# A change to a kernel

A Trainium2 kernel in raw Bass for eight cores. Each change is traced through the code before it is run; then its result is given, and at the end why.

## The inputs

From the reference program:

~~~python
D_MODEL = 1024
BATCH = 1
SEQ = 512
DEPTH = 1
DEC_BATCH = 8
DEC_SEQ = 1
PAST_LEN = 512
PAGE_SIZE = 128
HEAD_DIM = 64
HEADS_PER_GROUP = 4
DIL_GROUPS = ((128, 1), (512, 4), (2048, 16))
N_ATT_GROUPS = len(DIL_GROUPS)
ATT_WIDTH = N_ATT_GROUPS * HEADS_PER_GROUP * HEAD_DIM
ATT_OUT = HEADS_PER_GROUP * HEAD_DIM
QBLOCK = 128
POOL_WINDOWS = (2, 4, 8, 16)
N_POOL_GROUPS = len(POOL_WINDOWS)
POOL_WIDTH = D_MODEL // 2
POOL_GROUP = POOL_WIDTH // N_POOL_GROUPS
POOL_BUF = max(POOL_WINDOWS) - 1
SSM_WIDTH = D_MODEL // 2
SSM_GROUP_CH = 16
SSM_GROUPS = SSM_WIDTH // SSM_GROUP_CH
SSM_STATE = 64
N_BRANCH = 3
IN_COLS = 3 * ATT_WIDTH + POOL_WIDTH + SSM_WIDTH + N_BRANCH * D_MODEL
SPLIT_POINTS = (ATT_WIDTH, 2 * ATT_WIDTH, 3 * ATT_WIDTH,
                3 * ATT_WIDTH + POOL_WIDTH, 3 * ATT_WIDTH + POOL_WIDTH + SSM_WIDTH)
D_FF = ((8 * D_MODEL + 3 * 256 - 1) // (3 * 256)) * 256
ALPHA = (2 * DEPTH) ** 0.25
BETA = (8 * DEPTH) ** -0.25
LN_EPS = 1e-5
~~~

The reference program's inputs, by name, type and shape, before any split over the cores:

~~~text
x_prompt: float32 [1, 512, 1024]
x_sample: float32 [8, 1, 1024]
cache_k_w128: float32 [1, 8, 128, 4, 64]
cache_v_w128: float32 [1, 8, 128, 4, 64]
cache_k_w512: float32 [1, 8, 512, 4, 64]
cache_v_w512: float32 [1, 8, 512, 4, 64]
cache_k_w2048: float32 [1, 8, 512, 4, 64]
cache_v_w2048: float32 [1, 8, 512, 4, 64]
state_pool: float32 [1, 8, 15, 512]
state_ssm_re: float32 [1, 8, 32, 64]
state_ssm_im: float32 [1, 8, 32, 64]
w_in: float32 [1, 1024, 6400]
pool_w: float32 [1, 4, 128, 128]
pool_scale: float32 [1, 512]
ssm_lambda_re: float32 [1, 32, 64]
ssm_lambda_im: float32 [1, 32, 64]
ssm_b_re: float32 [1, 32, 64, 16]
ssm_b_im: float32 [1, 32, 64, 16]
ssm_c_re: float32 [1, 32, 16, 64]
ssm_c_im: float32 [1, 32, 16, 64]
ssm_d: float32 [1, 512]
ssm_log_step: float32 [1, 32]
ssm_w_glu: float32 [1, 512, 512]
w_br_att: float32 [1, 256, 1024]
w_br_pool: float32 [1, 512, 1024]
w_br_ssm: float32 [1, 512, 1024]
w_out: float32 [1, 1024, 1024]
ln1_g: float32 [1, 1024]
ln1_b: float32 [1, 1024]
ffn_w_gate: float32 [1, 1024, 2816]
ffn_w_up: float32 [1, 1024, 2816]
ffn_w_down: float32 [1, 2816, 1024]
ln2_g: float32 [1, 1024]
ln2_b: float32 [1, 1024]
~~~

## The kernel

This version passes the check below. Parts that the changes do not touch are left out, as marked.

~~~python
import math
from contextlib import ExitStack
import numpy as np
import concourse.bass as bass
from concourse import mybir
F32 = mybir.dt.float32
I32 = mybir.dt.int32
ALU = mybir.AluOpType
ACT = mybir.ActivationFunctionType
AX = mybir.AxisListType
P = 128
CORES = 8
D = 1024
SEQ, DEC = 512, 8
KD = D // P
FF = 2816
KF = FF // P
N_GROUPS, HEADS, E = 3, 4, 64
# ... lines 19 to 22 left out
PBUF = 15
MIX = 512
ATT = N_GROUPS * HEADS * E
COL_K, COL_V, COL_POOL, COL_SSM, COL_GATE = ATT, 2 * ATT, 3 * ATT, 3 * ATT + MIX, 3 * ATT + 2 * MIX
CH = 8
OWN = SEQ // CH
T = OWN + 1
# ... lines 30 to 35 left out
BIG = 1e30
ROUND = 1.5 * 2.0 ** 23
SLOPE = [[2.0 ** (-8.0 * (HEADS * g + h + 1) / 12) for h in range(HEADS)] for g in range(N_GROUPS)]
KEYS = SEQ + 2 * OWN + OWN
HALF_COLS, QUART = D // 2, D // 4
WIDE = HALF_COLS + QUART
PAIRS = 16
DKEYS = (P, P, PAST // DILATION[2])
DK = sum(DKEYS)
DCOLS = DK + N_GROUPS
TILES = 4
QUAD = P // TILES
# ... lines 48 to 50 left out
def group_table():
    win = "w_in"
    out = [(f"U{c}", KD, [(win, COL_SSM + P * c)]) for c in range(4)]
    wide = {f"{n}0{h}": [(win, c + P * h)] for n, c in (("K", COL_K), ("V", COL_V)) for h in range(2)}
    out += [("K00", KD, wide["K00"]),
            ("Q", KD, [(win, P * n) for n in range(6)]),
            ("K01", KD, wide["K01"]),
            ("K1", KD, [(win, COL_K + 256 + P * h) for h in range(2)]),
# ... lines 59 to 66 stand in the diff
        out += [(name, k, [(w, P * o) for o in range(4 if name == "GLU" else 8)])]
# ... lines 68 to 76 left out
for _name, _, _ in GROUPS:
    FIRST[_name] = sum(BLOCKS_OF[n] for n in FIRST)
N_BLOCKS = sum(BLOCKS_OF.values())
CHUNK = 16
N_CHUNKS = N_BLOCKS // CHUNK
assert N_BLOCKS % CHUNK == 0
# ... lines 83 to 91 stand in the diff
TAKEN_CHUNK, LAST_TAKEN = {}, {}
_whole = _halves = 0
for _name, _k, _panels in GROUPS:
    if _name in ROWS:
        assert FIRST[_name] % CHUNK == 0 and BLOCKS_OF[_name] % CHUNK == 0
        for _c in range(FIRST[_name] // CHUNK, (FIRST[_name] + BLOCKS_OF[_name]) // CHUNK):
# ... lines 98 to 106 stand in the diff
            for _b in range(_k):
                PANEL_OF_CHUNK[(FIRST[_name] + _j * _k + _b) // CHUNK] = (_whole, _halves)
        PANELS[_name] = (0, _halves) if _name in IN_HALVES else (_whole, 0)
VEC = {}
for _name, _n in (("ln1_g", 8), ("ln1_b", 8), ("ln2_g", 8), ("ln2_b", 8), ("pool_scale", 4), ("ssm_d", 4), ("lam_re", 16),
                  ("lam_im", 16), ("log_step", 16), ("h0_re", 16), ("h0_im", 16), ("rfix", 8)):
    _at = sum(s.stop - s.start for s in VEC.values())
    VEC[_name] = slice(_at, _at + _n)
# ... lines 115 to 130 stand in the diff
    starts = {first: count for first, count in AREAS.values()}
    for i in range(N_CHUNKS):
# ... lines 133 to 142 left out
def build(nc, io):
    ctx = ExitStack()
    with ctx:
        place = [((nc.sbuf_base + 31) // 32) * 32]
        def region(size):
            where = place[0]
            place[0] += (size + 31) // 32 * 32
            return where
        def at(name, shape, dt=F32, offset=None):
            where = region(4 * int(np.prod(shape[1:]))) if offset is None else offset
            return nc.alloc_sbuf_tensor_at(name, shape, dt, offset=where)
# ... lines 154 to 156 left out
            def at(self, name, shape, dt=F32):
                t = at(name, shape, dt, self.start + self.next)
                self.next += (4 * int(np.prod(shape[1:])) + 31) // 32 * 32
                assert self.next <= self.end, (name, self.next)
                return t
# ... lines 162 to 164 left out
            def at(self, name, shape):
                t = at(name, shape, F32, self.next)
                self.next += (4 * int(np.prod(shape[1:])) + 31) // 32 * 32
                assert self.next <= self.end, (name, self.next)
                return t
        ring_slots = [at(f"ring{n}", [P, CHUNK * P]) for n in range(RING0)]
        vec = at("vec", [P, N_VEC])
        ones = at("ones", [P, P])
        small = at("small", [P, 32])
        tg_place = region(4 * 3 * WIDE)
        tg = at("tg", [P, 3, WIDE], F32, tg_place)
        stat = at("stat", [P, 2, 6])
# ... lines 177 to 185 left out
        yp = at("yp", [P, 4, T])
# ... lines 187 to 196 left out
        dbias = at("dbias", [HEADS, DCOLS])
# ... lines 198 to 201 left out
        u_ssm = at("u_ssm", [P, 4, CH, T], F32, ring_area("u", region(4 * 4 * CH * T)))
# ... lines 203 to 206 left out
        early = Area(49312)
        ring_area("early", early.start)
        tail = Over(early.start + 4 * CHUNK * P * AREAS["early"][1], early.start + early.end)
        acc = tail.at("acc", [P, 2, 2 * HALF_COLS])
# ... lines 211 to 220 left out
        ust = [early.at(f"ust{n}", [P, 8, T]) for n in range(4)]
        vsb = early.at("vsb", [P, 4, 2 * T])
        wrot = early.at("wrot", [P, 2, 4, OWN])
        grot = early.at("grot", [P, 2, 4, OWN])
# ... lines 225 to 231 stand in the diff
        ident = at("ident", [P, P])
        q_t = at("q_t", [P, 6, T])
        att = Area(40608)
        k0, v0 = att.at("k0", [P, 2, COLS]), att.at("v0", [P, 2, COLS])
# ... lines 236 to 247 stand in the diff
        vd = att.at("vd", [P, 2, N_GROUPS])
        ptd = att.at("ptd", [P, 3, HEADS])
        late = Over(att.start, att.start + att.end)
        z, wide, m = (late.at(n, [P, WIDE]) for n in ("z", "wide", "m"))
        m_t = late.at("m_t", [P, KD, T])
        xh = late.at("xh", [P, WIDE])
        x1_t = late.at("x1_t", [P, KD, T])
        f_t = late.at("f_t", [P, KF, T])
# ... lines 256 to 259 left out
        ps = ctx.enter_context(nc.psum_tensor("ps", [P, 8, 512], F32))
        sems = {}
        def sem(name):
            if name not in sems:
                sems[name] = ctx.enter_context(nc.semaphore(name))
            return sems[name]
        panel_done, half_done = sem("panel_done"), [sem("half_done0"), sem("half_done1")]
        drained = [sem("drained0"), sem("drained1")]
        tile_done = [sem(f"tile_done{q}") for q in range(TILES)]
        def wait_tiles(engine, n):
            for q in range(TILES):
                engine.wait_ge(tile_done[q], n)
        def wait_panels(engine, count):
            whole, halves = count
            if whole:
                engine.wait_ge(panel_done, whole)
            if halves:
                for g in range(2):
                    engine.wait_ge(half_done[g], halves)
        def wait_group(engine, name):
            if name in ROWS:
# ... lines 281 to 291 stand in the diff
            engine.wait_ge(drained[slot_of(name)], INDEX[name] // 2 + 1)
        def bank(name, n=0):
            if name in PAIR:
                return ps[:, 4 + 2 * slot_of(name) + n, :]
            return ps[:, 2 * slot_of(name) + n, :]
        def narrow(name, panels, width=T, first=0):
# ... lines 298 to 304 left out
        own = x_own[:, :, 1, :]
# ... lines 306 to 312 left out
        def _(sp):
            half = CHUNK * P // 2
            def weights(i):
                turn = users[slots[i]].index(i)
                if turn:
                    before = users[slots[i]][turn - 1]
                    if before in TILED_CHUNK:
                        wait_tiles(sp, TILED_CHUNK[before])
                        if before in TAKEN_CHUNK:
                            sp.wait_ge(sem("taken_done"), TAKEN_CHUNK[before])
                    else:
                        wait_panels(sp, PANEL_OF_CHUNK[before])
                elif i == AREAS["u"][0]:
                    for ct in range(4):
                        sp.wait_ge(sem(f"stacked{ct}"), 16 * 8)
                elif i == AREAS["x"][0]:
                    wait_group(sp, "V01")
                    sp.wait_ge(sem("xbar_done"), 1)
                    sp.wait_ge(sem("own_done"), 2)
                elif i == AREAS["early"][0]:
                    sp.wait_ge(sem("h_done"), 4)
                if i == LATE_CONSTANTS:
                    for t, src in ((g2, "g2"), (b2, "b2")):
                        sp.dma_start(t[:, :], io[src]).then_inc(sem("gb_in"), 16)
                if i < N_CHUNKS - 1:
                    sp.dma_start(ring_slots[slots[i]][:, :], io["stream"][i]).then_inc(sem(f"chunk_in{slots[i]}"), 16)
# ... lines 339 to 349 stand in the diff
                    sp.dma_start(ring_slots[0][:, 0:half], io["stream"][0][:, 0:half]).then_inc(sem("first_in"), 16)
# ... lines 351 to 364 stand in the diff
            sp.wait_ge(sem("y_done"), 2)
            sp.dma_start(io["out_yd"], yout[QUAD - 1::QUAD, HALF_COLS:]).then_inc(sem("y_sent"), 16)
            sp.wait_ge(sem("y_sent"), 32)
        @block.gpsimd
        def _(pool):
            count = [0]
            tt = nc.gpsimd.tensor_tensor
            def link(ins):
                count[0] += 1
                ins.then_inc(sem("pool_seq"), 1)
                pool.wait_ge(sem("pool_seq"), count[0])
# ... lines 376 to 381 stand in the diff
            nc.gpsimd.tensor_copy(own, x[:, :, OWN0:COLS]).then_inc(sem("own_done"), 1)
            nc.gpsimd.tensor_copy(x_own[:, :, 4, :], x[:, :, OWN0:COLS]).then_inc(sem("own_done"), 1)
            pool.wait_ge(sem("ident_in"), 16)
            nc.gpsimd.tensor_scalar(eye2[:, :], ident[:, :], 2.0 * ALPHA, None, ALU.mult).then_inc(sem("eye_done"), 1)
            wait_drained(pool, "V01")
            wait_drained(pool, "KV2")
# ... lines 388 to 403 left out
        def _(pe):
            mm = nc.tensor.matmul
            def tr(out, in_):
                n = in_.partition_size()
                return nc.tensor.transpose(out, in_, ident[0:n, 0:n])
# ... lines 409 to 438 left out
            def gemm(name, blocks, panels):
                if name[0] != "U":
                    start_group(name)
                for j in range(panels):
# ... lines 443 to 458 left out
                    if name == "POOL":
                        c = T * (j % 2) + OWN
                        ins = mm(moves(name, j, 0)[0][1][:, c:c + 1], spool[:, P * j:P * j + P], sel[:, j:j + 1], start=False, stop=True,
                                 skip_group_check=True)
                    if name not in IN_HALVES:
                        ins.then_inc(panel_done, 1)
            def tiled(name):
                if name != "OUT":
                    start_group(name)
                blocks, panels = ROWS[name]
                n = P * panels
                half = n // 2
                dec = QUART
                src = {"BP": yp, "BS": ys, "BA": ya, "OUT": m_t, "DN": f_t}.get(name, x1_t if name[:2] == "FF" else own)
                seeded = name in ("OUT", "DN")
# ... lines 474 to 476 left out
                taken = TAKEN.get(name, 0)
                for i, k in enumerate(order):
                    b = FIRST[name] + i * panels
                    c = b // CHUNK
                    if b % CHUNK == 0:
# ... lines 482 to 509 stand in the diff
                            if used:
                                ins.then_inc(tile_done[q], 1)
                    for s in INSIDE.get((name, i), []):
# ... lines 513 to 523 stand in the diff
                        q = 2 * (k // 4) + g
                        mm(bank(name)[QUAD * q:QUAD * q + QUAD, P * (k % 4):P * (k % 4) + P], src[:, k, QUAD * g:QUAD * g + QUAD], eye2[:, :],
                           start=k % 4 == 0, stop=False, skip_group_check=True)
                for k in range(KD):
                    q = k // 2
# ... lines 529 to 555 stand in the diff
                    pe.wait_ge(sem("ft_done"), i - 1)
# ... lines 557 to 611 left out
                    pe.wait_ge(sem("scored"), hc)
# ... lines 613 to 629 left out
                pe.wait_ge(sem("scored"), 2)
# ... lines 631 to 720 left out
        def _(act):
            A = nc.scalar.activation
            def load(dst, src, name):
                act.dma_start(dst, src).then_inc(sem(name), 16)
# ... lines 725 to 729 left out
            load(bb[:, :, :, :], io["b"], "b_in")
# ... lines 731 to 737 stand in the diff
                    load(same[:, :, :], io["same"], "same_in")
# ... lines 739 to 750 stand in the diff
                if name[0] == "U":
# ... lines 752 to 756 left out
                    A(u_own[:, n, :], bank(name, 1)[:, OWN0 - SPLIT:COLS - SPLIT], ACT.Copy).then_inc(done, 1)
                elif name[:2] in ("K0", "V0"):
                    dst, n = {"K": k0, "V": v0}[name[0]], int(name[-1])
                    A(dst[:, n, 0:SPLIT], bank(name)[:, 0:SPLIT], ACT.Copy)
                    A(dst[:, n, SPLIT:COLS], bank(name, 1)[:, 0:COLS - SPLIT], ACT.Copy).then_inc(done, 1)
                elif name in ("K1", "V1"):
                    A((k1 if name == "K1" else v1)[:, :, :], narrow(name, 2, W1), ACT.Copy).then_inc(done, 1)
                elif name == "KV2":
                    A(k2[:, :, :], narrow(name, 2), ACT.Copy)
                    A(v2[:, :, :], narrow(name, 2, T, 2 * T), ACT.Copy).then_inc(done, 1)
                elif name == "Q":
                    A(q_t[:, :, :], narrow(name, 6), ACT.Copy).then_inc(done, 1)
                elif name == "POOL":
                    both = ps[:, 2 * slot_of(name):2 * slot_of(name) + 2, T:3 * T].rearrange("p b (g t) -> p b g t", g=2)
# ... lines 771 to 777 stand in the diff
            def bt_copy(ct):
                act.wait_ge(sem("bt_turned"), ct + 1)
                if ct:
                    for g in range(2):
                        act.wait_ge(sem(f"v_formed{g}"), ct)
                A(bt[:, :, :, :].rearrange("p n q s -> p n (q s)"), ps[:, 6:8, :], ACT.Copy).then_inc(sem("bt_copied"), 1)
            def v_copy(ct):
# ... lines 785 to 789 left out
            def vtok_copy():
# ... lines 791 to 794 left out
            def exp(hc):
# ... lines 796 to 803 left out
            def decode_exp():
# ... lines 805 to 813 left out
            def ya_copy():
                act.wait_ge(sem("pv_formed"), 2)
                act.wait_ge(sem("kv_sent"), 32)
                A(ya[:, :, :], ps[:, 4, 0:2 * T].rearrange("p (o t) -> p o t", o=2), ACT.Copy).then_inc(sem("ya_done"), 1)
            def gelu():
                act.wait_ge(sem("gel_in"), 1)
                A(gtmp[:, :, :], gtmp[:, :, :], ACT.Tanh, scale=math.sqrt(2 / math.pi)).then_inc(sem("gel_tanh"), 1)
            def std(n):
                A(small[:, 16:17], small[:, 0:1], ACT.Sqrt)
# ... lines 823 to 834 stand in the diff
                        ins = A(x1_t[:, k, 0:OWN], ps[:, c, OWN * h:OWN * h + OWN], ACT.Identity, bias=s, scale=g)
                    ins.then_inc(sem("x1_act"), 1)
            def f_tanh(i):
# ... lines 838 to 841 left out
                src = ff_part(name, 0)
                dst = ft[:, i % 2, 0:src.shape[1] * P].rearrange("p (a c) -> p a c", c=P)
                A(dst, src, ACT.Tanh, scale=0.5).then_inc(sem("f_tanh"), 1)
            def f_copy(i):
# ... lines 846 to 852 left out
                else:
                    A(f_t[:, 4 * i:4 * i + 2, 0:OWN], ps[:, c, 0:P].rearrange("p (h t) -> p h t", h=2), ACT.Copy)
                    A(f_t[:, 4 * i:4 * i + 2, OWN:T], ps[:, c, P:2 * P].rearrange("p (h r) -> p h r", h=2)[:, :, QUAD - 1:QUAD],
                      ACT.Copy).then_inc(sem("ft_done"), 1)
            def send_kv():
                for n, name in enumerate(("out_k", "out_v")):
                    act.wait_ge(sem("kv_packed"), n + 1)
                    act.dma_start(io[name], (k_out, v_out)[n][:, :, :]).then_inc(sem("kv_sent"), 16)
            def send_rest():
                wait_drained(act, "POOL")
# ... lines 863 to 871 stand in the diff
                else:
                    step[0](*step[1:])
# ... lines 874 to 886 left out
        def _(dve):
            V = nc.vector
            count = [0]
            told = {}
            def link(ins):
                count[0] += 1
                ins.then_inc(sem("dve_seq"), 1)
                dve.wait_ge(sem("dve_seq"), count[0])
            def tell(ins, name):
                told[name] = told.get(name, 0) + 1
                ins.then_inc(sem(name), 1)
                dve.wait_ge(sem(name), told[name])
# ... lines 899 to 1003 left out
            def spread():
                V.memset(e[:, 0, :, 0:1], 1.0)
                link(V.memset(e[:, 1, :, 0:1], 0.0))
                for k in range(6):
                    c = 1 << k
                    s_r, s_i = (rot[:, k, n, :].unsqueeze(1).unsqueeze(3).broadcast_to([P, 2, PAIRS, c]) for n in range(2))
                    w1, w2 = (x[:, 0:2 * PAIRS * c].rearrange("p (n q c) -> p n q c", n=2, q=PAIRS) for x in (t1, t2))
                    cmul(e[:, 0, :, c:2 * c], e[:, 1, :, c:2 * c], e[:, :, :, 0:c], s_r, s_i, False, w1, w2, lambda x, n: x[:, n])
# ... lines 1012 to 1019 stand in the diff
                link(V.memset(decay[:, :, 0:1], 0.0))
                dve.wait_ge(sem("v_copied"), ct + 1)
# ... lines 1022 to 1030 left out
                tell(ins, "v_used")
                cmul(h[:, 0, :, 0:OWN], h[:, 1, :, 0:OWN], grot[:, :, :, :], e_r, e_i, False, w1, w2, lambda x, n: x[:, n])
# ... lines 1033 to 1042 stand in the diff
                dve.wait_ge(sem("exp_done"), hc + 1)
# ... lines 1044 to 1070 left out
                V.tensor_tensor(yp[:, :, :], ps[:, 5, 0:4 * T].rearrange("p (o t) -> p o t", o=4), s, ALU.mult).then_inc(sem("yp_done"), 1)
# ... lines 1072 to 1074 left out
            def branch(name):
# ... lines 1076 to 1088 left out
                if name == "BS":
                    for i, part in enumerate(PARTS):
# ... lines 1091 to 1093 left out
                        else:
# ... lines 1095 to 1122 stand in the diff
                V.bn_aggr(mv[:, 0, :], ps[:, 5, 256:256 + 12])
                tell(V.bn_aggr(mv[:, 1, :], ps[:, 5, 288:288 + 24]), "var_done")
# ... lines 1125 to 1127 left out
            def norm_first():
# ... lines 1129 to 1152 stand in the diff
                wait_group(dve, name)
# ... lines 1154 to 1158 left out
                    dve.wait_ge(sem("f_turned"), i - 1)
# ... lines 1160 to 1170 stand in the diff
                    if b % CHUNK == 0 or i == first:
                        dve.wait_ge(sem(f"chunk_in{slots[c]}"), 16 * (users[slots[c]].index(c) + 1))
                    if name == "DN" and k % 4 == 0:
                        dve.wait_ge(sem("ft_done"), k // 4 + 1)
                    w = ring_slots[slots[c]][:, P * (b % CHUNK):P * (b % CHUNK) + n]
                    out, token = acc[:, side, 0:n], src[:, k, T - 1:T]
                    if i == 0:
                        older = list(TAKEN).index(name) - 2
                        if older >= 0:
                            wait_group(dve, list(TAKEN)[older])
                        ins = V.tensor_scalar(out, w, token, None, ALU.mult)
                    else:
                        ins = V.scalar_tensor_tensor(out, w, token, out, ALU.mult, ALU.add)
                    if (b + panels) % CHUNK == 0 or i == TAKEN[name] - 1:
                        tell(ins, "taken_done")
                    else:
                        link(ins)
# ... lines 1188 to 1192 left out
                    V.scalar_tensor_tensor(yout[:, part], both_banks("DN")[:, part], mv[:, kind, 0:1], g2[:, part], ALU.subtract, ALU.mult
                                           ).then_inc(sem("y_scaled"), 1)
# ... lines 1195 to 1230 left out
                    ins = V.scalar_tensor_tensor(diff[:, g, :], bank("POOL", g // 2)[:, c:c + T], 1.0 / POOL_W[g], upool[:, g, :],
                                                 ALU.mult, ALU.subtract)
# ... lines 1233 to 1242 left out
            scan(1)
# ... lines 1244 to 1264 stand in the diff
            branch("BS")
# ... lines 1266 to 1279 left out
def core_constants(core):
# ... lines 1281 to 1284 left out
        key_j[c:c + OWN], key_s[c:c + OWN] = j, s
# ... lines 1286 to 1300 stand in the diff
    dbias = np.stack([-np.array([SLOPE[g][h] for g in group]) * dist * E ** 0.5 for h in range(HEADS)]).astype(np.float32)
    rfix = np.empty((P, 4, 2), np.float32)
    sel = np.zeros((PBUF, 4), np.float32)
# ... lines 1304 to 1308 left out
    mask = np.stack([r[:, None] // n == np.arange(TILES)[None, :] for n in (P // 2, QUAD)], axis=1)
# ... lines 1310 to 1317 stand in the diff
    io = {n: nc.dram_tensor(n, s, F32, kind="ExternalInput").ap() for n, s in shapes.items()}
    io.update({n: nc.dram_tensor(n, s, F32, kind="ExternalOutput").ap() for n, s in outs.items()})
# ... lines 1320 to 1325 left out
def core_inputs(core, a):
# ... lines 1327 to 1336 left out
    cols["h0_re"], cols["h0_im"] = pairs(a["state_ssm_re"][0, core]), pairs(a["state_ssm_im"][0, core])
# ... lines 1338 to 1349 stand in the diff
    for g in range(N_GROUPS):
# ... lines 1351 to 1359 left out
def weight_stream(a):
    blocks = []
    for name, k, panels in GROUPS:
# ... lines 1363 to 1380 left out
        return np.stack([r.results[c][name] for c in range(CORES)])
# ... lines 1382 to 1401 left out
~~~

## The check

Each version is built for the chip and then run in the instruction-level simulator with its race detector on. The run must end, and the outputs must be finite and agree with the reference within bounds. A version can fail by a data race, a semaphore race, a deadlock, NaN or inf, wrong values, a read of memory that it has not written, or a refusal by the build. The simulator fills memory that was never written with NaN and refuses most reads of bytes that still belong to an earlier tile.

## Change 1, to the kernel above

~~~diff
--- before.py
+++ after.py
@@ -59,8 +59,8 @@
             ("V1", KD, [(win, COL_V + 256 + P * h) for h in range(2)]),
             ("V00", KD, wide["V00"]),
             ("KV2", KD, [(win, c + 512 + P * h) for c in (COL_K, COL_V) for h in range(2)]),
-            ("V01", KD, wide["V01"]),
-            ("POOL", KD, [(win, COL_POOL + P * g) for g in range(4)])]
+            ("POOL", KD, [(win, COL_POOL + P * g) for g in range(4)]),
+            ("V01", KD, wide["V01"])]
     for b, name in ((0, "GA"), (1, "GP"), (2, "GS")):
         out += [(name, KD, [(win, COL_GATE + D * b + P * o) for o in range(8)])]
     for name, w, k in (("BP", "w_br_pool", 4), ("GLU", "ssm_w_glu", 4), ("BA", "w_br_att", 2), ("BS", "w_br_ssm", 4), ("OUT", "w_out", KD)):
@@ -83,9 +83,10 @@
 IN_HALVES = ("Q", "KV2", "GLU")
 ROWS = {name: (k, len(panels)) for name, k, panels in GROUPS
         if name in ("GA", "GP", "GS", "BP", "BS", "BA", "OUT", "DN") or name[:2] == "FF"}
-TAKEN = {"GA": 6, "GP": 6, "GS": 6, "OUT": 6}
+TAKEN = {"GA": 7, "GP": 6, "GS": 8, "BP": 4, "OUT": 5}
 TAKEN.update({f"FF{i}": 6 for i in range(N_FF)})
-TAKEN["DN"] = 18
+TAKEN["FF0"] = 5
+TAKEN["DN"] = 16
 def k_order(name):
     return KORDER if name == "OUT" or name[:2] == "FF" else tuple(range(ROWS[name][0]))
 PANELS, PANEL_OF_CHUNK, TILED_CHUNK, LAST_TILED = {}, {}, {}, {}
@@ -98,9 +99,9 @@
             TILED_CHUNK[_c] = 1 + max([0, *TILED_CHUNK.values(), *LAST_TILED.values()])
             if _c < (FIRST[_name] + TAKEN.get(_name, 0) * len(_panels)) / CHUNK:
                 LAST_TAKEN[_name] = TAKEN_CHUNK[_c] = len(TAKEN_CHUNK) + 1
-        if _name == "DN":
-            TILED_CHUNK[_c] += 2
-        LAST_TILED[_name] = TILED_CHUNK[_c] + (_name in TAKEN and _name != "DN")
+        if _name in ("OUT", "DN"):
+            TILED_CHUNK[_c] += 1 + (_name == "DN")
+        LAST_TILED[_name] = TILED_CHUNK[_c] + (_name in TAKEN and _name not in ("OUT", "DN"))
     else:
         for _j in range(len(_panels)):
             _whole, _halves = _whole + (_name not in IN_HALVES), _halves + (_name in IN_HALVES)
@@ -115,16 +116,15 @@
 N_VEC = sum(s.stop - s.start for s in VEC.values())
 X_PIECES = ((0, 2), (2, 4), (4, 6), (6, 8))
 PAIR = ("U0", "U1")
-IDLE = {"start": 20, "x1": 4}
+IDLE = {"start": 20, "x1": 2}
 AFTER = {"K00": [("bt", 0)], "Q": [("v", 0), ("bt", 1)], "K01": [("v", 1)], "K1": [("bt", 2)], "V1": [("v", 2)], "V00": [("bt", 3)],
-         "KV2": [("v", 3)], "V01": [("vtok",)], "POOL": [("scores", 0)]}
+         "KV2": [("v", 3)], "V01": [("vtok",), ("scores", 0)]}
 INSIDE = {("GA", 3): [("scores", 1)], ("GA", 7): [("turn", 0)], ("GP", 3): [("turn", 1), ("dscores",)], ("GP", 7): [("y",)],
           ("GS", 1): [("dturn",)], ("GS", 2): [("pm",)], ("GS", 4): [("pv",)]}
 TAKEN_SIDE = {name: n % 2 for n, name in enumerate(TAKEN)}
 RING0 = 7
-BRIEF = {"tg": 7, "sc": 8}
-FREE0 = RING0 + len(BRIEF)
-AREAS = {"u": (10, 1), "x": (19, 2), "early": (21, 4)}
+BRIEF = {"sc": 11, "tg": 12}
+AREAS = {"u": (9, 1), "early": (21, 4), "x": (26, 2)}
 LATE_CONSTANTS = 45
 def chunk_slots():
     free, slots, n = list(range(RING0)), [], RING0
@@ -225,7 +225,9 @@
         decay = early.at("decay", [P, 4, OWN])
         hd = early.at("hd", [P, 2, PAIRS])
         cw = at("cw", [P, 2, PAIRS, 32])
-        hst = at("hst", [P, 4, 2, 4, T])
+        hst_place = region(4 * 4 * 2 * 4 * T)
+        hst = at("hst", [P, 4, 2, 4, T], F32, hst_place)
+        c_raw = at("c_raw", [P, 2, PAIRS, 16], F32, hst_place)
         poolw = at("poolw", [P, 4, P])
         spool = at("spool", [PBUF, MIX])
         sel = at("sel", [PBUF, 4])
@@ -236,12 +238,12 @@
         k1, v1 = att.at("k1", [P, 2, W1]), att.at("v1", [P, 2, W1])
         k2, v2 = att.at("k2", [P, 2, T]), att.at("v2", [P, 2, T])
         v_tok = att.at("v_tok", [P, 6, 2 * P])
-        bias = att.at("bias", [P, 2, KEYS])
+        bias = att.at("bias", [P, KEYS])
         sc_place = att.start + att.next
         sc = att.at("sc", [P, 2, KEYS])
         pt = att.at("pt", [P, 2, 6 * P])
         ring_slots += [nc.alloc_sbuf_tensor_at(f"brief_{name}", [P, CHUNK * P], F32, offset=where)
-                       for name, where in (("tg", tg_place), ("sc", sc_place))]
+                       for name, where in (("sc", sc_place), ("tg", tg_place))]
         kc = att.at("kc", [P, 2, DCOLS])
         cv = att.at("cv", [P, 3, 2 * P])
         qbd = att.at("qbd", [P, N_GROUPS, 2, HEADS])
@@ -281,11 +283,6 @@
                 wait_tiles(engine, LAST_TILED[name])
             else:
                 wait_panels(engine, PANELS[name])
-        def wait_chunk(engine, i):
-            if i in TILED_CHUNK:
-                wait_tiles(engine, TILED_CHUNK[i])
-            else:
-                wait_panels(engine, PANEL_OF_CHUNK[i])
         def slot_of(name):
             return INDEX[name] % 2
         def wait_drained(engine, name):
@@ -339,11 +336,6 @@
                 else:
                     sp.dma_start(ring_slots[slots[i]][:, 0:half], io["stream"][i][:, 0:half]).then_inc(sem(f"chunk_in{slots[i]}"), 16)
                     sp.dma_start(ring_slots[slots[i]][:, half:], io["stream"][i][:, half:]).then_inc(sem("last_in"), 16)
-            def stack(ct):
-                wait_drained(sp, f"U{ct}")
-                sp.wait_ge(sem("stack_zeros"), 1)
-                for g in range(8):
-                    sp.dma_start(ust[ct][:, g, :], u_ssm[16 * g:16 * g + 16, ct, :, :]).then_inc(sem(f"stacked{ct}"), 16)
             sp.dma_start(vec[:, :], io["vec"]).then_inc(sem("vec_in"), 16)
             for n, (k, end) in enumerate(X_PIECES):
                 if n == 0:
@@ -351,14 +343,7 @@
                 if n == 2:
                     sp.dma_start(ring_slots[0][:, half:], io["stream"][0][:, half:]).then_inc(sem("chunk_in0"), 16)
                 sp.dma_start(x[:, k:end, :], io["x"][:, k:end, :]).then_inc(sem(f"x_in{n}"), 16)
-            for i in range(1, FREE0):
-                weights(i)
-            stack(0)
-            stack(1)
-            weights(FREE0)
-            stack(2)
-            stack(3)
-            for i in range(FREE0 + 1, N_CHUNKS):
+            for i in range(1, N_CHUNKS):
                 weights(i)
             sp.wait_ge(sem("y_done"), 1)
             sp.dma_start(io["out_y"], yout[:, 0:HALF_COLS]).then_inc(sem("y_sent"), 16)
@@ -376,6 +361,7 @@
             nc.gpsimd.memset(ones[:, :], 1.0)
             nc.gpsimd.memset(small[:, 0:1], EPS)
             nc.gpsimd.memset(qbd[:, :, :, :], 0.0).then_inc(sem("ones_set"), 1)
+            nc.gpsimd.memset(cw[:, :, :, :], 0.0)
             nc.gpsimd.memset(u_ssm[:, :, 0:CH - 1, OWN:], 0.0).then_inc(sem("stack_zeros"), 1)
             for n in range(len(X_PIECES)):
                 pool.wait_ge(sem(f"x_in{n}"), 16)
@@ -482,28 +468,35 @@
                         pe.wait_ge(sem(f"chunk_in{slots[c]}"), 16 * (users[slots[c]].index(c) + 1))
                     if name == "OUT" and i % 4 == 0:
                         pe.wait_ge(sem("mt_act"), 1)
-                        pe.wait_ge(sem("mt_dve"), i // 4 + 1)
+                        if i:
+                            pe.wait_ge(sem("mt_dve"), 2)
                     if name == "FF0" and i % 2 == 0:
-                        pe.wait_ge(sem("x1_dve"), 1)
-                        pe.wait_ge(sem(("x1_act", "x1_dve")[i // 2 % 2]), (1, 2, 2, 3)[i // 2])
+                        pe.wait_ge(sem(("x1_act", "x1_dve")[i // 2 % 2]), (1, 1, 2, 3)[i // 2])
+                        if i == 4:
+                            pe.wait_ge(sem("x1_dve"), 2)
                     if name == "DN" and k % 4 == 0:
                         pe.wait_ge(sem("ft_done"), k // 4 + 1)
                     w = ring_slots[slots[c]][:, P * (b % CHUNK):P * (b % CHUNK) + n]
                     first, last = i == 0 and not seeded, i == blocks - 1
                     used = (b + panels) % CHUNK == 0
                     at_ = [half * (q // 2) if name == f"FF{N_FF - 1}" else dec * q for q in range(TILES)]
-                    if name == "DN" and last:
-                        pe.wait_ge(sem("last_in"), 16)
+                    if seeded and last:
+                        if name == "DN":
+                            pe.wait_ge(sem("last_in"), 16)
                         for q in range(TILES):
-                            mm(bank(name, 1)[QUAD * q:QUAD * q + QUAD, 0:dec], src[:, k, T - QUAD:T], w[:, at_[q]:at_[q] + dec],
-                               start=False, stop=True, skip_group_check=True).then_inc(tile_done[q], 1)
+                            ins = mm(bank(name, 1)[QUAD * q:QUAD * q + QUAD, 0:dec], src[:, k, T - QUAD:T], w[:, at_[q]:at_[q] + dec],
+                                     start=False, stop=name == "DN", skip_group_check=True)
+                            if name == "DN":
+                                ins.then_inc(tile_done[q], 1)
+                        if name == "OUT":
+                            closing(name, at_, True)
                     for q in range(TILES):
                         h, g = q // 2, q % 2
                         ins = mm(bank(name)[QUAD * q:QUAD * q + QUAD, 0:half], src[:, k, QUAD * g:QUAD * g + QUAD],
                                  w[:, half * h:half * h + half], start=first, stop=last, skip_group_check=seeded)
-                        if used and (i < taken or name == "DN" and last):
+                        if used and (i < taken or seeded and last):
                             ins.then_inc(tile_done[q], 1)
-                    if i >= taken and not (name == "DN" and last):
+                    if i >= taken and not (seeded and last):
                         for q in range(TILES):
                             ins = mm(bank(name, 1)[QUAD * q:QUAD * q + QUAD, 0:dec], src[:, k, T - QUAD:T], w[:, at_[q]:at_[q] + dec],
                                      start=i == taken and not seeded, stop=last and (name == "DN" or not taken), skip_group_check=seeded or taken > 0)
@@ -513,11 +506,13 @@
                         todo[s[0]](*s[1:])
                     if name == "DN" and i == 8:
                         turn_f(N_FF - 1)
-                    if taken and i == (blocks - 3 if name == "DN" else blocks - 1):
-                        pe.wait_ge(sem("taken_done"), LAST_TAKEN[name])
-                        for q in range(TILES):
-                            mm(bank(name, 1)[QUAD * q:QUAD * q + QUAD, 0:dec], ones[:, 0:QUAD], acc[:, TAKEN_SIDE[name], at_[q]:at_[q] + dec],
-                               start=False, stop=last, skip_group_check=True).then_inc(tile_done[q], 1)
+                    if taken and name != "OUT" and i == (blocks - 3 if name == "DN" else blocks - 1):
+                        closing(name, at_, last)
+            def closing(name, at_, last):
+                pe.wait_ge(sem("taken_done"), LAST_TAKEN[name])
+                for q in range(TILES):
+                    mm(bank(name, 1)[QUAD * q:QUAD * q + QUAD, 0:QUART], ones[:, 0:QUAD], acc[:, TAKEN_SIDE[name], at_[q]:at_[q] + QUART],
+                       start=name not in ("OUT", "DN") and TAKEN[name] == ROWS[name][0], stop=last, skip_group_check=True).then_inc(tile_done[q], 1)
             def residual(name, src):
                 for k in range(KD):
                     for g in range(2):
@@ -529,27 +524,22 @@
                     mm(bank(name, 1)[QUAD * q:QUAD * q + QUAD, P * (k % 2):P * (k % 2) + P], src[:, k, T - QUAD:T], eye2[:, :],
                        start=k % 2 == 0, stop=False, skip_group_check=True)
             def turn_m():
-                pe.wait_ge(sem("m_done"), 1)
-                for b in range(2):
-                    ins = tr(ps[:, 5, P * b:P * b + P], m[:, HALF_COLS + P * b:HALF_COLS + P * b + P])
-                ins.then_inc(sem("m_turned"), 1)
-                for n, c in enumerate((4, 6)):
-                    pe.wait_ge(sem("m_done"), n + 2)
+                for n, c in enumerate((4, 6, 5)):
+                    pe.wait_ge(sem("m_done"), n + 1)
                     for b in range(2):
                         ins = tr(ps[:, c, P * b:P * b + P], m[:, 2 * P * n + P * b:2 * P * n + P * b + P])
                     ins.then_inc(sem("m_turned"), 1)
             def turn_x():
                 pe.wait_ge(sem("xh_done"), 1)
-                for b in range(2):
-                    ins = tr(ps[:, 5, P * b:P * b + P], xh[:, HALF_COLS + P * b:HALF_COLS + P * b + P])
-                ins.then_inc(sem("x_turned"), 1)
-                pe.wait_ge(sem("xh_done"), 2)
                 for b, c in ((0, 4), (1, 6)):
                     tr(ps[:, c, 0:P], xh[:, P * b:P * b + P]).then_inc(sem("x_turned"), 1)
+                pe.wait_ge(sem("xh_done"), 2)
+                for b, c in ((2, 7), (3, 5)):
+                    tr(ps[:, c, 0:P], xh[:, P * b:P * b + P]).then_inc(sem("x_turned"), 1)
                 wait_drained(pe, "OUT")
-                tr(ps[:, 7, 0:P], xh[:, 2 * P:3 * P]).then_inc(sem("x_turned"), 1)
-                pe.wait_ge(sem("x1_dve"), 1)
-                tr(ps[:, 5, 0:P], xh[:, 3 * P:4 * P]).then_inc(sem("x_turned"), 1)
+                for b in range(2):
+                    ins = tr(ps[:, 5, P + P * b:2 * P + P * b], xh[:, HALF_COLS + P * b:HALF_COLS + P * b + P])
+                ins.then_inc(sem("x_turned"), 1)
             def turn_f(i):
                 wait_drained(pe, f"FF{i}")
                 if i >= 2:
@@ -731,7 +721,7 @@
             load(ident[:, :], io["ident"], "ident_in")
             def loads(n):
                 if n == 0:
-                    load(cw[:, :, :, :], io["c"], "c_in")
+                    load(c_raw[:, :, :, :], io["c"], "c_in")
                     load(spool[:, :], io["spool"], "const_in")
                     load(sel[:, :], io["sel"], "const_in")
                 elif n == 1:
@@ -739,12 +729,25 @@
                     load(mask[:, :, :], io["mask"], "same_in")
                     load(poolw[:, :, :], io["poolw"], "poolw_in")
                 elif n == 2:
-                    load(bias[:, :, :], io["bias"], "bias_in")
+                    load(bias[:, :], io["bias"], "bias_in")
                     load(dbias[:, :], io["dbias"], "bias_in")
                 else:
                     load(kc[:, :, 0:DK], io["kc"], "kc_in")
                     load(cv[:, 0:2, :], io["cv"][:, 0:2, :], "cv_in")
                     load(cv[0:DKEYS[2], 2, :], io["cv"][0:DKEYS[2], 2, :], "cv_in")
+            def spread_c():
+                act.wait_ge(sem("c_in"), 16)
+                act.wait_ge(sem("stack_zeros"), 1)
+                for n, sign in enumerate((1.0, -1.0)):
+                    for g in range(2):
+                        r = slice(E * g, E * g + E)
+                        ins = A(cw[r, n, :, 16 * g:16 * g + 16], c_raw[r, n, :, :], ACT.Copy, scale=sign)
+                ins.then_inc(sem("c_spread"), 1)
+            def stack(ct):
+                wait_drained(act, f"U{ct}")
+                act.wait_ge(sem("stack_zeros"), 1)
+                for g in range(8):
+                    act.dma_start(ust[ct][:, g, :], u_ssm[16 * g:16 * g + 16, ct, :, :]).then_inc(sem(f"stacked{ct}"), 16)
             def drain(name):
                 wait_group(act, name)
                 done = drained[slot_of(name)]
@@ -771,7 +774,7 @@
                     A(upool[:, :, :].rearrange("p (b g) t -> p b g t", g=2), both, ACT.Copy).then_inc(sem("upool_done"), 1)
                 elif name[0] == "G" and name != "GLU":
                     if name == "GA":
-                        wait_chunk(act, BRIEF["tg"])
+                        wait_panels(act, PANEL_OF_CHUNK[BRIEF["tg"]])
                     A(tg[:, "APS".index(name[1]), :], both_banks(name), ACT.Tanh, scale=0.5).then_inc(done, 1)
                 elif name == "GLU":
                     A(gtmp[:, :, :], narrow(name, 4), ACT.Tanh, scale=0.25).then_inc(done, 1)
@@ -823,12 +826,12 @@
                 act.wait_ge(sem("var_done"), n + 1)
                 A(std_t[:, :], mv[:, :, 1], ACT.Sqrt, bias=small[:, 0:1]).then_inc(sem("std_done"), 1)
             def m_copy():
-                act.wait_ge(sem("m_turned"), 2)
+                act.wait_ge(sem("m_turned"), 1)
                 A(m_t[:, :, 0:OWN].rearrange("p (h b) t -> p b h t", h=2)[:, 0:2],
                   ps[:, 4, 0:2 * P].rearrange("p (b h t) -> p b h t", b=2, h=2), ACT.Copy).then_inc(sem("mt_act"), 1)
             def x1_copy():
                 for b, c in ((0, 4), (2, 7)):
-                    act.wait_ge(sem("x_turned"), b + 2)
+                    act.wait_ge(sem("x_turned"), b + 1)
                     for h in range(2):
                         k = 4 * h + b
                         g, s = (vec[:, VEC[f"ln1_{v}"]][:, k:k + 1] for v in "gb")
@@ -863,9 +866,10 @@
                 act.dma_start(io["out_pool"], upool[:, :, :]).then_inc(sem("pool_sent"), 16)
                 act.wait_ge(sem("h_done"), 4)
                 act.dma_start(io["out_h"], hfin[:, :, :, :]).then_inc(sem("h_sent"), 16)
-            for step in ("U0", (loads, 0), "U1", (loads, 1), "U2", (loads, 2), "U3", (loads, 3), "K00", (bt_copy, 0), "Q", (v_copy, 0),
+            for step in ("U0", (stack, 0), "U1", (stack, 1), (loads, 0), (loads, 1), "U2", (stack, 2), (loads, 2), "U3", (stack, 3), (loads, 3), (spread_c,),
+                         "K00", (bt_copy, 0), "Q", (v_copy, 0),
                          (bt_copy, 1), "K01", (v_copy, 1), "K1", (bt_copy, 2), "V1", (v_copy, 2), "V00", (bt_copy, 3), "KV2", (v_copy, 3),
-                         "V01", (vtok_copy,), "POOL", (exp, 0), (exp, 1), "GA", (send_kv,), (turned, 0), (turned, 1), (decode_exp,),
+                         "POOL", "V01", (vtok_copy,), (exp, 0), (exp, 1), "GA", (send_kv,), (turned, 0), (turned, 1), (decode_exp,),
                          "GP", (gelu,), (send_rest,), (decode_turned,), (ya_copy,), "GS", "GLU"):
                 if isinstance(step, str):
                     drain(step)
@@ -1012,8 +1016,7 @@
                 h0 = vec[:, VEC["h0_re"].start:VEC["h0_im"].stop].rearrange("p (n a) -> p n a", n=2)
                 s_r, s_i = (v(n).unsqueeze(1).broadcast_to([P, 2, PAIRS]) for n in (LBR, LBI))
                 cmul(hd[:, 0], hd[:, 1], h0, s_r, s_i, False, par[:, W1_:W1_ + 2, :], par[:, W3_:W3_ + 2, :], lambda x, n: x[:, n, :])
-                dve.wait_ge(sem("c_in"), 16)
-                link(V.tensor_scalar(cw[:, 1], cw[:, 1], -1.0, None, ALU.mult))
+                dve.wait_ge(sem("c_spread"), 1)
             def scan(ct):
                 aq = slice(4 * ct, 4 * ct + 4)
                 link(V.tensor_copy(decay[:, :, :], par[:, A8, aq].unsqueeze(2).broadcast_to([P, 4, OWN])))
@@ -1033,10 +1036,11 @@
                 tell(V.tensor_copy(hfin[:, :, aq, :], h[:, :, :, OWN - 1:T]), "h_done")
             def scores(hc):
                 if hc == 0:
-                    wait_chunk(dve, BRIEF["sc"])
+                    wait_panels(dve, PANEL_OF_CHUNK[BRIEF["sc"]])
                 dve.wait_ge(sem("s_formed"), hc + 1)
-                V.tensor_tensor(sc[:, hc, 0:SEQ], ps[:, 7, :], bias[:, hc, 0:SEQ], ALU.add)
-                tell(V.tensor_tensor(sc[:, hc, SEQ:KEYS], ps[:, 6, 0:KEYS - SEQ], bias[:, hc, SEQ:KEYS], ALU.add), "scored")
+                ratio = SLOPE[0][2 * hc] / SLOPE[0][0]
+                V.scalar_tensor_tensor(sc[:, hc, 0:SEQ], bias[:, 0:SEQ], ratio, ps[:, 7, :], ALU.mult, ALU.add)
+                tell(V.scalar_tensor_tensor(sc[:, hc, SEQ:KEYS], bias[:, SEQ:KEYS], ratio, ps[:, 6, 0:KEYS - SEQ], ALU.mult, ALU.add), "scored")
                 link(V.reduce_max(small[:, 2 + hc:3 + hc], sc[:, hc, :], AX.X))
                 tell(V.tensor_scalar(small[:, 4 + hc:5 + hc], small[:, 2 + hc:3 + hc], -E ** -0.5, None, ALU.mult), "max_done")
             def normalise(hc):
@@ -1095,28 +1099,23 @@
                             ins.then_inc(done, 1)
                             wait_drained(dve, name)
                         tell(V.scalar_tensor_tensor(m[:, part], wide[:, part], 0.25, z[:, part], ALU.mult, ALU.add), "m_done")
-            PARTS = (slice(HALF_COLS, WIDE), slice(0, QUART), slice(QUART, HALF_COLS))
-            def decode_column(ready, src, dst):
-                dve.wait_ge(sem(ready), 1)
+            PARTS = (slice(0, QUART), slice(QUART, HALF_COLS), slice(HALF_COLS, WIDE))
+            def decode_column(ready, count, src, dst):
+                dve.wait_ge(sem(ready), count)
                 view = src.rearrange("p (b q r) -> p q b r", b=2, q=TILES)[:, :, :, QUAD - 1]
                 return view, dst[:, :, T - 1].rearrange("p (q b) -> p q b", q=TILES)
             def m_copy():
-                view, dst = decode_column("m_turned", ps[:, 5, 0:2 * P], m_t)
-                V.tensor_copy(dst, view).then_inc(sem("mt_dve"), 1)
-                dve.wait_ge(sem("m_turned"), 3)
+                dve.wait_ge(sem("m_turned"), 2)
                 V.tensor_copy(m_t[:, :, 0:OWN].rearrange("p (h b) t -> p b h t", h=2)[:, 2:4],
                               ps[:, 6, 0:2 * P].rearrange("p (b h t) -> p b h t", b=2, h=2)).then_inc(sem("mt_dve"), 1)
+                view, dst = decode_column("m_turned", 3, ps[:, 5, 0:2 * P], m_t)
+                V.tensor_copy(dst, view).then_inc(sem("mt_dve"), 1)
             def moments(n, name):
                 dve.wait_ge(sem("same_in"), 32)
-                if name == "DN":
-                    wait_tiles(dve, LAST_TILED[name] - 1)
-                    V.bn_stats(stat[:, 1, :], bank(name, 1)[:, 0:QUART])
-                    wait_group(dve, name)
-                    link(V.bn_stats(stat[:, 0, :], bank(name)[:, 0:HALF_COLS]))
-                else:
-                    wait_group(dve, name)
-                    V.bn_stats(stat[:, 0, :], bank(name)[:, 0:HALF_COLS])
-                    link(V.bn_stats(stat[:, 1, :], bank(name, 1)[:, 0:QUART]))
+                wait_tiles(dve, LAST_TILED[name] - 1)
+                V.bn_stats(stat[:, 1, :], bank(name, 1)[:, 0:QUART])
+                wait_group(dve, name)
+                link(V.bn_stats(stat[:, 0, :], bank(name)[:, 0:HALF_COLS]))
                 tell(V.tensor_tensor(rstat[:, :, :, :], stat[:, :, :].unsqueeze(2).broadcast_to([P, 2, TILES, 6]),
                                      mask[:, :, :].unsqueeze(3).broadcast_to([P, 2, TILES, 6]), ALU.mult), "stat_done")
                 dve.wait_ge(sem("stat_spread"), n + 1)
@@ -1129,24 +1128,26 @@
                 moments(0, "OUT")
                 inverse(0)
                 for i, part in enumerate(PARTS):
-                    kind = 1 if i == 0 else 0
+                    kind = i // 2
                     ins = V.tensor_scalar(xh[:, part], both_banks("OUT")[:, part], mv[:, kind, 0:1], rstd[:, kind:kind + 1],
                                           ALU.subtract, ALU.mult)
                     if i < 2:
                         ins.then_inc(sem("xh_done"), 1)
                     else:
                         ins.then_inc(drained[slot_of("OUT")], 1)
-                view, dst = decode_column("x_turned", ps[:, 5, 0:2 * P], x1_t)
-                g, b = (vec[:, VEC[f"ln1_{c}"]].rearrange("p (q b) -> p q b", q=TILES) for c in "gb")
-                link(V.tensor_tensor(dst, view, g, ALU.mult))
-                tell(V.tensor_tensor(dst, dst, b, ALU.add), "x1_dve")
-                for b, c in ((1, 6), (3, 5)):
-                    dve.wait_ge(sem("x_turned"), b + 2)
+                def main(b, c):
+                    dve.wait_ge(sem("x_turned"), b + 1)
                     for h in range(2):
                         k = 4 * h + b
                         g, s = (vec[:, VEC[f"ln1_{v}"]][:, k:k + 1] for v in "gb")
                         ins = V.tensor_scalar(x1_t[:, k, 0:OWN], ps[:, c, OWN * h:OWN * h + OWN], g, s, ALU.mult, ALU.add)
                     ins.then_inc(sem("x1_dve"), 1)
+                main(1, 6)
+                view, dst = decode_column("x_turned", 5, ps[:, 5, P:3 * P], x1_t)
+                g, b = (vec[:, VEC[f"ln1_{c}"]].rearrange("p (q b) -> p q b", q=TILES) for c in "gb")
+                link(V.tensor_tensor(dst, view, g, ALU.mult))
+                V.tensor_tensor(dst, dst, b, ALU.add).then_inc(sem("x1_dve"), 1)
+                main(3, 5)
             def swiglu(i):
                 name = f"FF{i}"
                 dve.wait_ge(sem("f_tanh"), i + 1)
@@ -1160,11 +1161,15 @@
                 V.tensor_tensor(o_, s_, up, ALU.mult).then_inc(drained[slot_of(name)], 1)
             def take(name, first, last):
                 blocks, panels = ROWS[name]
-                n, side, src = P * panels, TAKEN_SIDE[name], {"D": f_t, "F": x1_t, "G": own, "O": m_t}[name[0]]
+                n, side, src = P * panels, TAKEN_SIDE[name], {"D": f_t, "F": x1_t, "G": own, "O": m_t, "B": yp}[name[0]]
                 if name == "GA":
                     dve.wait_ge(sem("own_done"), 1)
                 if name == "OUT":
-                    dve.wait_ge(sem("mt_dve"), 1)
+                    dve.wait_ge(sem("mt_dve"), 2)
+                if name == "FF0":
+                    dve.wait_ge(sem("x1_dve"), 2)
+                if name == "BP":
+                    dve.wait_ge(sem("yp_done"), 1)
                 for i, k in list(enumerate(k_order(name)))[first:last]:
                     b = FIRST[name] + i * panels
                     c = b // CHUNK
@@ -1244,21 +1249,24 @@
             averages()
             scan(2)
             scan(3)
+            take("GA", 0, 5)
             pool_diff()
             dve.wait_ge(sem("bias_in"), 32)
             scores(0)
-            take("GA", 0, 3)
+            take("GA", 5, 6)
             scores(1)
             normalise(0)
-            take("GA", 3, 6)
+            take("GA", 6, 7)
             normalise(1)
             take("GP", 0, 4)
             decode()
             take("GP", 4, 6)
             take("GS", 0, 1)
             gelu()
-            take("GS", 1, 6)
+            take("GS", 1, 5)
             pool_scale()
+            take("GS", 5, 8)
+            take("BP", 0, 4)
             branch("BP")
             glu()
             branch("BA")
@@ -1286,15 +1294,15 @@
     q = CH * j + CH - 1
     cols = np.arange(PARTNER0, SEQ)
     keys = [np.arange(SEQ), cols, np.arange(OWN0, SEQ)]
-    bias = np.empty((P, 2, KEYS), np.float32)
-    for h in range(HEADS):
+    bias = np.empty((P, KEYS), np.float32)
+    for h in range(2):
         at = 0
         for g in range(N_GROUPS):
             p = CH * key_j[keys[g]] + key_s[keys[g]]
             dist = q[:, None] - p[None, :]
             seen = (dist >= 0) & (dist <= WINDOWS[g]) & (dist % DILATION[g] == 0) & (p + core - (CH - 1) >= 0)[None, :]
             r = slice(64 * (h % 2), 64 * (h % 2) + 64)
-            bias[r, h // 2, at:at + len(p)] = np.where(seen, -SLOPE[g][h] * dist * E ** 0.5, -BIG)
+            bias[r, at:at + len(p)] = np.where(seen, -SLOPE[g][h] * dist * E ** 0.5, -BIG)
             at += len(p)
     dist = np.concatenate([np.arange(n, 0, -1) * d for n, d in zip(DKEYS, DILATION)] + [np.zeros(N_GROUPS)])
     group = np.concatenate([np.repeat(np.arange(N_GROUPS), DKEYS), np.arange(N_GROUPS)])
@@ -1310,8 +1318,8 @@
     return {"bias": bias, "dbias": dbias, "rfix": rfix.reshape(P, 8), "sel": sel, "ident": np.eye(P, dtype=np.float32), "same": same, "mask": mask}
 def build_program(nc):
     shapes = {"stream": [N_CHUNKS, P, CHUNK * P], "x": [P, KD, COLS], "vec": [P, N_VEC], "b": [P, 2, PAIRS, 16],
-              "c": [P, 2, PAIRS, 32], "ident": [P, P], "spool": [PBUF, MIX], "sel": [PBUF, 4],
-              "poolw": [P, 4, P], "bias": [P, 2, KEYS], "dbias": [HEADS, DCOLS], "kc": [P, 2, DK], "cv": [P, 3, 2 * P],
+              "c": [P, 2, PAIRS, 16], "ident": [P, P], "spool": [PBUF, MIX], "sel": [PBUF, 4],
+              "poolw": [P, 4, P], "bias": [P, KEYS], "dbias": [HEADS, DCOLS], "kc": [P, 2, DK], "cv": [P, 3, 2 * P],
               "same": [P, 2, P], "mask": [P, 2, TILES], "g2": [P, WIDE], "b2": [P, WIDE]}
     outs = {"out_k": [P, 6, T], "out_v": [P, 6, T], "out_pool": [P, 4, T], "out_h": [P, 2, PAIRS, 2], "out_y": [P, HALF_COLS],
             "out_yd": [TILES, QUART]}
@@ -1338,12 +1346,12 @@
     const = core_constants(core)
     cols["rfix"] = const.pop("rfix")
     out["vec"] = np.concatenate([cols[n] for n in VEC], axis=1)
-    b, c = np.zeros((2, E, 2, PAIRS, 16), np.float32), np.zeros((2, E, 2, PAIRS, 2, 16), np.float32)
+    b, c = np.zeros((2, E, 2, PAIRS, 16), np.float32), np.zeros((2, E, 2, PAIRS, 16), np.float32)
     for n, (bn, cn) in enumerate((("ssm_b_re", "ssm_c_re"), ("ssm_b_im", "ssm_c_im"))):
         for g in range(2):
             b[g, :, n, :, :] = a[bn][0].reshape(PAIRS, 2, E, 16)[:, g].transpose(1, 0, 2)
-            c[g, :, n, :, g, :] = a[cn][0].reshape(PAIRS, 2, 16, E)[:, g].transpose(2, 0, 1)
-    out["b"], out["c"] = b.reshape(P, 2, PAIRS, 16), c.reshape(P, 2, PAIRS, 32)
+            c[g, :, n, :, :] = a[cn][0].reshape(PAIRS, 2, 16, E)[:, g].transpose(2, 0, 1)
+    out["b"], out["c"] = b.reshape(P, 2, PAIRS, 16), c.reshape(P, 2, PAIRS, 16)
     out["spool"] = a["state_pool"][0, core]
     out["poolw"] = a["pool_w"][0].transpose(1, 0, 2)
     keys, values = [], np.zeros((P, 3, 2 * P), np.float32)
~~~

### Trace

1. Hunks in order.
 - POOL moves ahead of V01 in the groups.
 - TAKEN becomes GA 7, GP 6, GS 8, BP 4, OUT 5, FF0 5, DN 16; OUT gains one tile count.
 - IDLE, AFTER, BRIEF and AREAS change; `FREE0` goes.
 - `c_raw` is laid over `hst`; `bias` halves; the brief slots swap.
 - `wait_chunk` goes; `stack` moves from SP to ACT; Pool clears `cw`.
 - PE: new waits for OUT and FF0, a `closing` helper, reordered `turn_m` and `turn_x`.
 - ACT: `spread_c`, new wait counts, new step order.
 - DVE: `c_spread`, one bias with a ratio, PARTS, moments, norm and take orders.
 - Host: bias and c shapes.

2. Group order. POOL has index 11 (slot 1, banks 2 and 3) and V01 has 12 (slot 0). Blocks before GA are 32+8+48+8+16+16+8+32+32+8 = 208, exactly 13 chunks, so GA's alignment assertion holds. ACT's steps also put POOL before V01. V01 is now the last group before GA, and the x area waits for V01, `xbar_done` and `own_done` before chunk 26. The last reader of x is therefore covered.

3. Brief slots. Chunk 11 holds blocks 176 to 191, which are POOL panels; chunk 12 holds the end of POOL and V01. All are untiled, so `wait_panels(PANEL_OF_CHUNK[...])` replaces `wait_chunk` with a defined key. From `sc_place`, sc takes 5632 bytes and pt 6144, 11776 in all, which hold a chunk of 8192; kc lies beyond. tg has 9216. Does the slot numbering still match `ring_slots`, now that u begins at 9, before 11? The body of the chunk loop and of `ring_area` is left out; this stays open. Whether an unseen line still names `FREE0` cannot be read either.

4. Stacking. `stack(ct)` waits for U's drain and `stack_zeros`, then queues 8 DMAs for a total of 128. SP's chunk 9 waits for `16 * 8` on each. ACT reaches stack 3 straight after U3 (chunk 1), so SP's stop at chunk 9 cannot block it.

5. `cw`. Pool clears it, then u_ssm, and only the second increments `stack_zeros`. The Trainium skill's GPSIMD page says each Q7 core takes up the next instruction after its own share, and an instruction completes when all eight cores are done; the second completion therefore covers the first. `spread_c` waits for 16 on `c_in` and for `stack_zeros`, and writes rows 0 to 63 to columns 0 to 15 and rows 64 to 127 to columns 16 to 31, with n = 1 negated. That equals the old host layout plus the old DVE negation. c_raw is 2048 bytes inside hst's 8320. DVE waits for `c_spread` before the scans, and ACT is a strict FIFO, so later state writes follow all four reads.

6. Bias. SLOPE[g][2+e]/SLOPE[g][e] is 2^(-16/12) for every g and e, which is the ratio at hc = 1; at hc = 0 it is 1. The mask stays near -4e29. Each instruction has one SBUF and one PSUM tensor, which is legal.

7. Early take. `take("GA", 0, 5)` precedes `pool_diff`, which releases POOL. GA on PE is now in POOL's slot, so PE must wait for `pool_diff`. Is that a cycle? The take needs chunks 13 to 15 loaded, not GA multiplied. Those reuse buffers of about chunks 3 to 5, consumed by Q and K01, well before POOL. No cycle appears. acc lies over the tail of the early area. scan(3) waits for `v_copied` at 4, so the PE and ACT work behind it is past.

8. Tile counts.
 - GA, taken 7: main matmuls increment at i = 1, 3, 5, the decode one at i = 7, then closing: 4 + 1. LAST_TILED agrees.
 - GS, taken 8: i = 7 increments on its main matmul; closing has `start=True`, as no decode matmul opened the bank.
 - BP, taken 4: the same, two chunks plus one. Its `yp` is waited for through `yp_done`.
 - OUT, taken 5: i = 1, 3 main, 5 decode, 7 closing and then main: 3 + 2, equal to 4 chunks + 1.
 - DN, taken 16: 11 chunk increments, a closing at i = 19 and the extra at i = 21: 13 = 11 + 2.

9. Accumulator sides. GA 0, GP 1, GS 0, BP 1, OUT 0. BP's `older` is GP, so DVE waits for GP's closing before overwriting side 1. PE's closing for GS needs takes 5 to 7, which DVE issues after `pool_scale`; that needs pm at GS row 2, before the closing. The chain moves forward. `taken_done` counts run in group order, and DVE takes in that order.

10. OUT. Banks 4, 6, 5 are turned in that order. ACT waits for 1; DVE waits for 2 and then 3. `mt_dve` is 1 after the main half and 2 after the decode column. PE waits for 2 at i = 4, before its first decode matmul at i = 5. Rows 0 to 3 are k = 0, 4, 1, 5 if KORDER follows the copies; its definition is left out. `moments` reads the decode bank at LAST_TILED - 1, which is the closing, while PE's last matmuls write the other bank: no collision.

11. First norm. `xh_done` 1 covers columns 0 to 255, 2 covers 256 to 511, and the third part increments drained. `x_turned` goes 1 bank 4, 2 bank 6, 3 bank 7, 4 and 5 bank 5. ACT waits for 1 and 3, DVE for 2 and 5. Does PE write bank 5 while DVE reads it? DVE's first read of the turned data waits for 5, after PE's last write there in `turn_x`. `x1_dve` is 1, 2 (decode), 3; FF0 asks for act 1, dve 1, act 2 with dve 2, dve 3. Decode matmuls start at i = 5, behind dve 2.

12. Reordered PARTS in the BS branch. The unseen condition chooses which pass releases the slot; the printed `else` increments done and waits. Three ordered parts with three `m_done` tells match `turn_m` waiting for n + 1.

13. Weighing. Every printed count, bank and overlay closes. The riskiest new access is the write of hst over c_raw, closed by `dve.wait_ge(sem("c_spread"), 1)`; the remaining doubt is the unseen slot numbering of step 3. The forecast is a pass.

Verdict before the run: it passes the check (chance of passing: 75 in 100).

### Result

The version passed the check. It also gave the right result on a Trainium2 chip.

## Why change 1 passed

A near version deadlocked:

~~~text
DeadlockException: Deadlock detected!
simulate(): machine quiescent with 38 timeline(s) still parked — deadlock:
  core 0 I-1529: parked on SemWait { wait: SyncWait { sync_type: semaphore, id: 184, ant_name: Some("stat_done"), wait_mode: sem_ge_imm, wait_value: Some(1), wait_reg: None }, receive_overhead_ns: 29 }
  core 0 I-2241: parked on SemWait { wait: SyncWait { sync_type: semaphore, id: 208, ant_name: Some("var_done"), wait_mode: sem_ge_imm, wait_value: Some(1), wait_reg: None }, receive_overhead_ns: 8 }
[cut]
~~~

From that version to this one:

~~~diff
--- before.py
+++ after.py
@@ -101,5 +101,5 @@
                 LAST_TAKEN[_name] = TAKEN_CHUNK[_c] = len(TAKEN_CHUNK) + 1
         if _name in ("OUT", "DN"):
-            TILED_CHUNK[_c] += 2
+            TILED_CHUNK[_c] += 1 + (_name == "DN")
         LAST_TILED[_name] = TILED_CHUNK[_c] + (_name in TAKEN and _name not in ("OUT", "DN"))
     else:
~~~

The count most easily broken is OUT's tile total. OUT has 8 rows of 8 panels, 64 blocks, 4 chunks. With `"OUT": 5`, each `tile_done` semaphore gains 1 at rows 1 and 3 (main matmuls), 1 at row 5 (decode), then at row 7 one from `closing` and one from the last main matmuls: 5 in all. `TILED_CHUNK[_c] += 1 + (_name == "DN")` makes the total 4 + 1 = 5. DN has 11 chunks and gains 8 + 2 + 1 + 1 + 1 = 13, so its 2 is right.

The near version's `+= 2` set OUT's total to base + 6. In `moments`, the wait for `LAST_TILED[name] - 1` could be met at 5, but `wait_group(dve, name)` asked for 6. The next increment would come from FF0, which needs x1, which needs those moments. So `tell(..., "stat_done")` never ran. That fits the message: one wait on `stat_done` at 1 and one on `var_done` at 1, likely the tensor and scalar engines in the first norm. The rule is from the code: a wait may not exceed the increments that can come before it.

The trace in hindsight. The forecast was right. Step 8 decided it: it counted OUT as 3 + 2, equal to 4 chunks + 1, the very sum the near version had wrong, and DN as 13, which both versions have right. Step 10 used the same total correctly: the decode bank is read at count 4, after `closing`, while the fifth increment belongs to the other bank. Step 3's slot numbering, step 7's "about chunks 3 to 5", step 10's KORDER and step 12's condition rested on left-out lines; the simulator pass settles those doubts for this version there, and the chip run gave the right result.

To carry over. When a change moves or adds the matmuls that increment a completion semaphore, count the increments of each affected group by row and compare the sum with the constant its waiters use, separately for each group that shares the formula.
